# A change to a kernel

A Trainium2 kernel in Tile. Each change is traced through the code before it is run; then its result is given, and at the end why.

## The inputs

From the reference program:

~~~python
D_MODEL = 1024
BATCH = 1
SEQ = 256
DEPTH = 2
N_A_LAYERS = DEPTH // 2
N_B_LAYERS = DEPTH - N_A_LAYERS
PLE_DIM = 256
DN_ALPHA = (2.0 * DEPTH) ** 0.25
DN_BETA = (8.0 * DEPTH) ** -0.25
NORM_EPS = 1e-5
ML_HEADS = 8
ML_QK_DIM = D_MODEL // (2 * ML_HEADS)
ML_V_DIM = D_MODEL // ML_HEADS
ML_CHUNK = 64
ML_Q_END = ML_HEADS * ML_QK_DIM
ML_K_END = 2 * ML_HEADS * ML_QK_DIM
ML_V_END = ML_K_END + ML_HEADS * ML_V_DIM
ML_I_END = ML_V_END + ML_HEADS
ML_F_END = ML_I_END + ML_HEADS
ML_IN_COLS = ML_F_END + D_MODEL
MLA_HEADS = 8
MLA_NOPE_DIM = 128
MLA_ROPE_DIM = 64
MLA_V_DIM = 128
MLA_KV_RANK = 256
MLA_Q_RANK = 384
ROPE_THETA = 10000.0
ATTN_BLOCK = 128
PEER_HEADS = 8
PEER_N_KEYS = 128
PEER_N_EXPERTS = PEER_N_KEYS * PEER_N_KEYS
PEER_KEY_DIM = 256
PEER_HALF = PEER_KEY_DIM // 2
PEER_TOPK = 16
PEER_BLOCK = 128
DEPTH_2 = 1
RET_HEADS = 4
RET_QK_DIM = 128
RET_V_DIM = 256
RET_CHUNK = 128
RET_QK_W = RET_HEADS * RET_QK_DIM
RET_V_W = RET_HEADS * RET_V_DIM
def setup_inputs(seed=0):
    out = dict(first_inputs(seed))
    for name, value in second_inputs(seed + 1).items():
        if name != "x":
            out[name + "_2"] = value
    return out
def setup_inputs(seed=0):
    import zlib
    import numpy as np
    out = dict(_drawn_inputs(seed))
    spreads = {}
    factors = {'kv_norm_g': 4.924, 'b_q_norm_g': 6.532, 'na_rel_bias_2': 8.0, 'ffn2_post_norm_2': 3.654}
    for name, (base, spread) in spreads.items():
        noise = np.random.default_rng([zlib.crc32(name.encode()), seed]).standard_normal(out[name].shape)
        drawn = base * np.exp(spread * noise) if base else spread * noise
        out[name] = __import__('jax').numpy.asarray(drawn.astype(out[name].dtype))
    for name, factor in factors.items():
        out[name] = (out[name] * factor).astype(out[name].dtype)
    return out
~~~

## The kernel

This version passes the check below. Parts that the changes do not touch are left out, as marked.

~~~python
import math
from contextlib import ExitStack
import numpy as np
import concourse.bass as bass
import concourse.tile as tile
from concourse import mybir
F32 = mybir.dt.float32
F32R = mybir.dt.float32r
F16 = mybir.dt.float16
I32 = mybir.dt.int32
U32 = mybir.dt.uint32
AF = mybir.ActivationFunctionType
ALU = mybir.AluOpType
AX = mybir.AxisListType.X
PSUM = bass.MemoryType.PSUM
P = 128
D = 1024
S = 256
NT = S // P
KC = D // P
DEPTH = 2
ALPHA = (2.0 * DEPTH) ** 0.25
LN_EPS = 1e-5
RMS_EPS = 1e-6
NEG = -1e30
LOWEST = -3.0e38
H8 = 8
TOPK = 16
FF = 2816
UNIT = 1024
PI = math.pi
TAIL = 3
PLE_TAIL = 5
FF_TAIL = 6
PACE = 4
GATE_SCALE = 2.0 ** 15
def t_units(w):
    k, n = w.shape
    a = w.reshape(k // P, P, n // P, P).transpose(2, 1, 0, 3)
    return [u.reshape(P, -1) for u in a]
def n_units(w):
    return list(w.reshape(-1, P, w.shape[1]))
def k_units(w, per):
    k, n = w.shape
    a = w.reshape(k // P // per, per, P, n).transpose(0, 2, 1, 3)
    return [u.reshape(P, -1) for u in a]
def half_split(w, heads, dim):
    a = w.reshape(w.shape[0], heads, 2, dim // 2)
    return a[:, :, 0].reshape(w.shape[0], -1), a[:, :, 1].reshape(w.shape[0], -1)
def units_mlstm(i):
    w = i["a_w_in"][0]
    qk = t_units(w[:, :1024])
    og, wo = n_units(w[:, 2064:3088]), n_units(i["a_w_out"][0])
    v = n_units(w[:, 1024:2048])
    out = v[:ML_GATES] + k_units(w[:, 2048:2064], 8) + v[ML_GATES:] + [qk[0], qk[4]]
    for todo in ML_BESIDE:
        for what, n in todo:
            out += [qk[n], qk[4 + n]] if what == "qk" else [{"og": og, "wo": wo}[what][n]]
    return out + wo[KC - TAIL:] + n_units(i["ple_w_proj"][0])
ML_GATES = 5
ML_BESIDE = (
# ... lines 62 to 65 left out
def units_peer(i, layer):
    out = t_units(i["peer_w_q"][layer])
    u = i["peer_u"][layer].reshape(P, P, KC, P).transpose(0, 3, 2, 1)
    out += [b.reshape(P, -1) for b in u]
    return out + n_units(i["peer_v"][layer]) + n_units(i["ple_w_gate"][layer])
# ... lines 71 to 81 left out
    of = {
        "kn": kn,
        "qr": [q.reshape(3, P, 256).transpose(1, 0, 2).reshape(P, -1) for q in (q1, q2)],
        "qn": [qn[:, :, h].transpose(1, 0, 2).reshape(P, -1) for h in range(4)],
        "v": n_units(v),
        "wo": n_units(i["b_w_out"][0]),
# ... lines 88 to 91 left out
MLA_BESIDE = (
# ... lines 93 to 95 left out
FF_FIRST = 4
def ffn_order():
    nb = FF // P
    order, ready = [], list(range(FF_FIRST))
    for j in range(FF_FIRST, nb):
        order.append(("in", j))
        outs = [o for o in ready if o < nb - FF_TAIL][:2] if j > FF_FIRST else []
        order += [("out", o) for o in outs]
        ready = [o for o in ready if o not in outs] + [j]
    return order + [("out", o) for o in ready if o < nb - FF_TAIL]
def units_ffn(i, n):
    wi, wo = i[f"ffn{n}_w_in_2"][0], i[f"ffn{n}_w_out_2"][0]
    g, u, o = t_units(wi[:, :FF]), t_units(wi[:, FF:]), n_units(wo)
    c = FF_FIRST * P
    out = n_units(np.concatenate([wi[:, :c], wi[:, FF:FF + c]], 1))
    for what, j in ffn_order():
        out += [g[j], u[j]] if what == "in" else [o[j]]
    return out + o[-FF_TAIL:]
def units_mix(i):
    w = i["w_mix_in_2"][0]
    c = np.cumsum([0, 512, 512, 1024, 1024, 512, 512, 512, 1024, 1024])
    rq, rk, rv, rg, nq, nk, nv, g1, g2 = (w[:, c[j]:c[j + 1]] for j in range(9))
    out = n_units(rv)
    t = [t_units(x) for m in (rk, rq) for x in half_split(m, 4, 128)]
    for g in range(2):
        out += [t[0][g], t[1][g], t[2][g], t[3][g]]
    out += n_units(rg) + t_units(nk) + t_units(nq) + k_units(nv, 2)
    out += n_units(g1) + n_units(i["w_ret_out_2"][0]) + n_units(g2)
    return out + n_units(i["w_na_out_2"][0]) + n_units(i["w_mix_out_2"][0])
STAGES = ("mlstm", "peer0", "mla", "peer1", "ffn1", "mix", "ffn2")
def units_of(stage, i):
    if stage[:4] == "peer":
        return units_peer(i, int(stage[4]))
    if stage[:3] == "ffn":
        return units_ffn(i, int(stage[3]))
    return {"mlstm": units_mlstm, "mla": units_mla, "mix": units_mix}[stage](i)
def host_constants():
    f = np.float32
    a = np.arange(P)
    c = {}
    c["ident"] = np.eye(P, dtype=f)
    c["iota"] = np.tile(np.arange(P, dtype=f), (P, 1))
    c["after"] = (a[:, None] > a[None, :]).astype(f)
    c["upto"] = (a[:, None] <= a[None, :]).astype(f)
    c["causal"] = np.where(a[None, :] <= a[:, None], f(0), f(NEG)).astype(f)
    sel = np.zeros((H8, H8, P), f)
    sel[a[:H8], a[:H8]] = 1
    c["sel"] = sel.reshape(H8, H8 * P)
    inv = (np.float32(10000.0) ** (-np.arange(0, 64, 2, dtype=f) / f(64))).astype(f)
    c["inv_freq"] = np.tile(inv, 4)[:, None].copy()
    half = 64
    inv2 = (f(1) / (f(10000.0) ** np.linspace(0.0, 1.0, half, dtype=f))).astype(f)
    ang = (np.arange(S, dtype=f)[:, None] * inv2[None, :]).astype(f)
    c["ret_cos"] = np.tile(np.cos(ang).astype(f).T, (2, 1))
    c["ret_sin"] = np.tile(np.sin(ang).astype(f).T, (2, 1))
    t = np.arange(S, dtype=f)[None, :]
    s = np.arange(S, dtype=f)[:, None]
    c["ret_fwd"] = np.maximum(t - s, 0).astype(f)
    c["ret_bwd"] = np.maximum(s - t, 0).astype(f)
    return c
def na_bias(rel):
    q = np.arange(S)
    row, col = q // 64, q % 64
    ri = row[None, :] - row[:, None] + 7
    ci = np.clip(col[None, :] - col[:, None] + 15, 0, 30)
    start = np.clip(col - 8, 0, 48)
    inside = (col[None, :] >= start[:, None]) & (col[None, :] < start[:, None] + 16)
    flat = np.concatenate([rel.reshape(H8, -1), np.full((H8, 1), NEG, rel.dtype)], 1)
    at = np.where(inside, ri * 31 + ci, 15 * 31)
    return np.ascontiguousarray(flat[:, at])
class Ring:
    def __init__(self, size, new):
        self.size, self.new, self.units = size, new, []
class Stream:
    def __init__(self, k, pool, tag, size, widths, src, raw=3, parts=3):
        self.pool = pool
        self.k, self.tag, self.size, self.widths, self.src = k, tag, size, widths, src
        self.n, self.i, self.loaded, self.done, self.oldest = len(widths), 0, 0, 0, 0
        self.raw, self.ahead = raw, parts
        self.raws, self.parts = {}, {}
        self.on_pool, self.on_dma = set(), set()
        self.rings = [Ring(parts, lambda i: [self.tile(i, x, F32R, parts) for x in ("hi", "lo")])]
        self.start, self.until = 0, 0
    def tile(self, i, what, dt, bufs):
        return self.pool.tile([P, self.size], dt, tag=self.tag + what, name=f"{self.tag}{what}{i}", bufs=bufs)
    def extend(self, ring, until):
        self.rings = [self.rings[0], ring]
        self.start, self.until = self.i, until
        self.tail_at(until)
    def tail_at(self, i):
        self.on_pool.update(range(i, i + 2))
    def target(self):
        if self.i < self.until:
            return min(self.i + self.ahead + min((self.i - self.start) // PACE, self.rings[1].size), self.until + self.ahead)
        return self.i + self.ahead
    def load(self, i):
        t = self.tile(i, "raw", F32, self.raw)
        w = self.widths[i]
        self.k.nc.sync.dma_start(out=t[:, :w], in_=self.src[i, :, :w])
        self.raws[i] = t
    def ring(self, i):
        rings = self.rings[:1]
        if i < self.until:
            size = self.rings[1].size
            left = self.until - 1 - i
            if left < size:
                rings = self.rings[1:]
            elif left >= TAIL:
                rings = self.rings[::1 if left // size % 2 else -1]
        for r in rings:
            if len(r.units) < r.size or r.units[-r.size] < self.oldest:
                return r
    def prep(self, i, ring):
        k, w = self.k, self.widths[i]
        t = self.raws.pop(i)
        ring.units.append(i)
        hi, lo = ring.new(i)
        if i in self.on_dma:
            k.nc.scalar.mul(lo[:, :w], t[:, :w], -1.0)
            k.nc.scalar.copy(hi[:, :w], t[:, :w])
            k.nc.gpsimd.dma_start(out=lo[:, :w], in_=self.src[i, :, :w], accum_op=ALU.add)
        else:
            k.split(t[:, :w], hi[:, :w], lo[:, :w], pool=i in self.on_pool)
        self.parts[i] = (hi[:, :w], lo[:, :w])
    def fill(self):
        while self.done < min(self.n, self.target()):
            ring = self.ring(self.done)
            if ring is None:
                break
            self.load_ahead()
            self.prep(self.done, ring)
            self.done += 1
        self.load_ahead()
    def load_ahead(self):
        while self.loaded < min(self.n, self.done + self.raw):
            self.load(self.loaded)
            self.loaded += 1
    def next(self, hold=False):
        if not hold:
            self.oldest = self.i
        self.fill()
        self.i += 1
        return self.parts.pop(self.i - 1)
    def release(self):
        self.oldest += 1
        self.fill()
class Keys(Stream):
    def __init__(self, k, pool, layer, room):
        super().__init__(k, pool, "k", P, [P] * 16, None)
        self.room = room
        for i in range(0, 16, 4):
            c = slice(16 * layer + i, 16 * layer + i + 4)
            k.nc.scalar.dma_start(out=room[:, i:i + 4], in_=k.a["keys"][c].rearrange("i p n -> p i n"))
    def load(self, i):
        self.raws[i] = self.room[:, i]
class Net:
    def __init__(self, tc, ctx, ins, widths, out):
        self.tc, self.nc, self.a, self.out = tc, tc.nc, ins, out
        self.n = 0
        self.late = []
        self.gp = ctx.enter_context(tc.tile_pool(name="gp", bufs=1))
        self.dp = ctx.enter_context(tc.tile_pool(name="dp", bufs=1, space=bass.MemoryType.DRAM))
        self.pp = ctx.enter_context(tc.tile_pool(name="pp", bufs=1, space=PSUM))
        nc = self.nc
        self.w = Stream(self, ctx.enter_context(tc.tile_pool(name="wp", bufs=1)), "w", UNIT, sum(widths, []), ins["wst"])
        self.until = 0
        self.x = [self.gp.tile([P, D], F32, tag=f"x{i}", name=f"x{i}") for i in range(NT)]
        self.ident = self.gp.tile([P, P], F32, tag="ident", name="ident")
        self.mhalf = self.gp.tile([P, 16], F32, tag="mhalf", name="mhalf")
        nc.vector.memset(self.mhalf, -0.5)
        self.scratch = self.gp.tile([P, 1], F32, tag="scratch", name="scratch")
    def start(self, first, gain):
        nc = self.nc
        with self.tc.tile_pool(name="start", bufs=1) as pool:
            nc.scalar.copy(self.mhalf[:, :1], self.mhalf[:, 1:2])
            self.w.load_ahead()
            t = self.t(pool, [P, KC, S], "xTin")
            for k in range(0, KC, 2):
                nc.scalar.dma_start(out=t[:, k:k + 2], in_=self.a["xT"][:, k:k + 2])
# ... lines 275 to 282 left out
            else:
                self.load_x()
                g = self.bcast(pool, gain, D, "preg")
                for ti in range(NT):
                    self.pre_rms(pool, ti, g)()
            if first != STAGES[0]:
                if gain is None:
                    self.load_x()
    def expect(self, func):
        self.tc.keep_in_program_order(self.nc.scalar.activation(self.scratch, self.mhalf[:, :1], func))
    def more(self, pool, tail=TAIL, until=None):
        new = lambda i: [self.t(pool, [P, UNIT], f"more{x}", F32R, bufs=tail) for x in ("hi", "lo")]
        self.w.extend(Ring(tail, new), until or self.until)
    def in_order(self):
        return self.tc.manual_schedule(engines={mybir.EngineType.DVE})
    def load_x(self):
        for i in range(NT):
            self.load(self.x[i], self.a["x"][i * P:(i + 1) * P, :], self.nc.sync)
    def nm(self, s):
        self.n += 1
        return f"{s}_{self.n}"
    def t(self, pool, shape, tag, dt=F32, bufs=1):
        return pool.tile(shape, dt, tag=tag, name=self.nm(tag), bufs=bufs)
    def ps(self):
        return self.pp.tile([P, 512], F32, tag="ps", name=self.nm("ps"), bufs=4)
    def ac(self):
        return self.pp.tile([P, 512], F32, tag="acc", name=self.nm("acc"), bufs=4)
    def acc(self):
        return [[self.ac() for _ in range(2)] for _ in range(NT)]
    def load(self, out, in_, queue=None):
        d = (queue or self.nc.scalar).dma_start(out=out, in_=in_)
        if queue is self.nc.sync:
            self.tc.keep_in_program_order(d)
    def const(self, name, shape, pool):
        t = pool.tile(shape, F32, tag="c_" + name, name=self.nm("c_" + name), bufs=1)
        self.load(t, self.a[name])
        return t
    def bcast(self, pool, ap, n, tag, queue=None):
        t = self.t(pool, [P, n], tag)
        self.load(t, bass.AP(tensor=ap.tensor, offset=ap.offset, ap=[[0, P], [1, n]]), queue)
        return t
    def split(self, src, hi, lo, pool=False):
        self.nc.scalar.copy(hi, src)
        (self.nc.gpsimd if pool else self.nc.vector).tensor_tensor(lo, src, hi.bitcast(F32), op=ALU.subtract)
    def mm(self, ps, a, b, start, stop):
        mm = self.nc.tensor.matmul
        mm(ps, a[0], b[0], start=start, stop=False)
        mm(ps, a[0], b[1], start=False, stop=False)
        mm(ps, a[1], b[0], start=False, stop=stop)
    def new_xT(self, pool=None, tag="xT", chunks=KC, bufs=1):
        pool = pool or self.gp
        t = self.t(pool, [P, 2, chunks, S], tag, F32R, bufs=bufs)
        return t[:, 0], t[:, 1]
    def transpose_split(self, src, xT, ti, c0, n):
        nc = self.nc
        for g in range(0, n, 4):
            m = min(4, n - g)
            ps = self.ps()
            for j in range(m):
                nc.tensor.transpose(ps[:, j * P:(j + 1) * P], src[:, (g + j) * P:(g + j + 1) * P], self.ident)
            v = ps[:, :m * P].rearrange("p (c t) -> p c t", c=m)
            hi = xT[0][:, c0 + g:c0 + g + m, ti * P:(ti + 1) * P]
            lo = xT[1][:, c0 + g:c0 + g + m, ti * P:(ti + 1) * P]
            self.split(v, hi, lo)
    def rstd(self, pool, var, n, eps, more=None):
        t = self.t(pool, [P, n], "rstd", bufs=4)
        if more is None:
            self.nc.vector.tensor_scalar_add(t, var, float(eps))
        else:
            self.nc.vector.tensor_scalar(t, var, more, float(eps), op0=ALU.add, op1=ALU.add)
        self.nc.gpsimd.tensor_tensor(t, t, self.mhalf[:, :n], op=ALU.pow)
        return t
    def cols(self, ps, xT, unit, nk=KC):
        w = [u.rearrange("p (k c) -> p k c", k=nk) for u in unit]
        for k in range(nk):
            self.mm(ps[:, :S], (w[0][:, k], w[1][:, k]), (xT[0][:, k], xT[1][:, k]), k == 0, k == nk - 1)
    def cols_late(self, ps, xT, unit):
        mm = self.nc.tensor.matmul
        w = [u.rearrange("p (k c) -> p k c", k=KC) for u in unit]
        steps = [(0, k, part) for k in range(KC) for part in range(2)] + [(1, k, 0) for k in range(KC)]
        for n, (of, k, part) in enumerate(steps):
            mm(ps[:, :S], w[of][:, k], xT[part][:, k], start=n == 0, stop=n == len(steps) - 1)
    def rows(self, xT, nk=KC, done=None, before=False, then=None):
        acc = self.acc()
        n = nk - self.w.rings[1].size if done else nk
        if done:
            self.w.tail_at(self.w.i + nk)
        if before:
# ... lines 371 to 373 left out
        for k in range(TAIL if before else 0, n):
            self.rows_k(acc, xT, k, self.w.next(), k == 0, k == nk - 1)
        if done:
            self.rows_tail(acc, [(xT, k) for k in range(n, nk)], n == 0, done)
        return acc
    def rows_tail(self, acc, parts, start, done):
        n = len(parts)
        ws = [self.w.next(hold=j > 0) for j in range(n)]
        for ti in range(NT):
            steps = done(ti, acc[ti])
            for h in range(2):
                for j, (xT, k) in enumerate(parts):
                    self.rows_k(acc, xT, k, ws[j], start and j == 0, j == n - 1, (ti,), (h,))
                next(steps)
            if ti:
                self.late.pop(0)()
            self.late.append(next(steps))
        for _ in range(n):
            self.w.release()
    def flush(self):
        while self.late:
            self.late.pop(0)()
    def rows_head(self, acc, xT):
        ws = [self.w.next(hold=k > 0) for k in range(TAIL)]
        for ti in range(NT):
            if ti:
                self.flush()
            for k in range(TAIL):
                self.rows_k(acc, xT, k, ws[k], k == 0, False, (ti,))
                if ti == NT - 1:
                    self.w.release()
    def rows_k(self, acc, xT, k, w, start, stop, tiles=range(NT), halves=range(2)):
        mm = self.nc.tensor.matmul
        for ti in tiles:
            hi, lo = (x[:, k, ti * P:(ti + 1) * P] for x in xT)
            for a, b, first, last in ((hi, 0, start, False), (hi, 1, False, False), (lo, 0, False, stop)):
                for h in halves:
                    mm(acc[ti][h], a, w[b][:, h * 512:(h + 1) * 512], start=first, stop=last)
    def halves(self, t):
        return [t[:, :512], t[:, 512:]]
    def to_xT(self, ti, src):
        if ti == 0:
            self.xT = self.new_xT()
        for h, s in enumerate(self.halves(src)):
            self.transpose_split(s, self.xT, ti, 4 * h, 4)
    def layer_norm(self, pool, gb):
        nc = self.nc
        g, b = (self.halves(t) for t in gb)
        def done(ti, acc):
            x = self.x[ti]
            st = self.t(pool, [P, 2, 6], "lnst", bufs=2)
            for h, xh in enumerate(self.halves(x)):
                nc.vector.scalar_tensor_tensor(xh, xh, ALPHA, acc[h], op0=ALU.mult, op1=ALU.add)
                nc.vector.bn_stats(st[:, h], xh)
                yield
# ... lines 429 to 433 left out
            for h, xh in enumerate(self.halves(x)):
                nc.vector.scalar_tensor_tensor(xh, xh, r, b[h], op0=ALU.mult, op1=ALU.add)
            yield lambda: self.to_xT(ti, x)
        return done
    def pre_rms(self, pool, ti, g):
        nc = self.nc
        y = self.t(pool, [P, D], "rmsy", bufs=2)
        ms = self.t(pool, [P, 2], "rms2", bufs=4)
        for h, xh in enumerate(self.halves(self.x[ti])):
            nc.scalar.activation(self.halves(y)[h], xh, AF.Square, scale=1.0 / 32, accum_out=ms[:, h:h + 1])
        r = self.rstd(pool, ms[:, 0:1], 1, RMS_EPS, ms[:, 1:2])
        for h, xh in enumerate(self.halves(self.x[ti])):
            nc.vector.scalar_tensor_tensor(self.halves(y)[h], xh, r, self.halves(g)[h], op0=ALU.mult, op1=ALU.mult)
        return lambda: self.to_xT(ti, y)
    def post_rms(self, pool, g, factor, pre):
        nc = self.nc
        def done(ti, acc):
            x = self.x[ti]
            y = self.t(pool, [P, D], "posty", bufs=2)
# ... lines 453 to 469 left out
        new = lambda: self.t(pool, [P, n], self.nm("ls"))
# ... lines 471 to 485 left out
    def mlstm(self, gain):
        nc, v, tc = self.nc, self.nc.vector, self.tc
        mm = nc.tensor.matmul
        with tc.tile_pool(name="ml", bufs=1) as pool, self.in_order():
# ... lines 490 to 492 left out
            def values(ks):
                for k in ks:
                    self.rows_k(acc, self.xT, k, self.w.next(), k == 0, k == KC - 1)
# ... lines 496 to 508 left out
            values(range(ML_GATES, ML_GATES + 1))
            def rounded(src, shape, tag):
                t = self.t(pool, shape, tag, F32R)
                nc.scalar.copy(t, src)
                return t
            uptor = rounded(upto, [P, P], "uptor")
# ... lines 515 to 533 left out
            def keep_values():
                for ti in range(NT):
                    for h in range(2):
                        c = slice(h * 512, (h + 1) * 512)
                        self.split(acc[ti][h], vh[:, 0, ti, c], vh[:, 1, ti, c])
            def pair(j, between=None):
                for dst, scale in ((qT, 1.0), (kT, 0.125)):
                    ps = self.ps()
                    self.cols(ps, self.xT, self.w.next())
                    if between:
                        between()
                        between = None
                    nc.scalar.mul(dst[:, 0, j], ps[:, :S], scale)
                    v.scalar_tensor_tensor(dst[:, 1, j], ps[:, :S], scale, dst[:, 0, j].bitcast(F32), op0=ALU.mult, op1=ALU.subtract)
            pair(0, keep_values)
# ... lines 549 to 555 left out
            B = self.t(pool, [P, NT + 1, H8], "B")
            v.tensor_copy(B, ps[:, :24].rearrange("p (a b) -> p a b", a=NT + 1))
            B, own = B[:, :NT], B[:, ::2]
            spans = (slice(0, P), slice(P, P + S))
            at = self.t(pool, [H8, 384], "at")
            ps = self.ps()
            for n, (m, rc) in enumerate(((uptor, 0), (afterr, 0), (uptor, 1))):
                c = slice(n * P, (n + 1) * P)
                for part in range(2):
                    mm(ps[:H8, c], lfr[:, part, rc * 8:(rc + 1) * 8], m, start=part == 0, stop=part == 1)
                v.tensor_tensor(at[:, c], zT[:8, rc * P:(rc + 1) * P], ps[:H8, c], op=ALU.add if n == 1 else ALU.subtract)
            aT = self.t(pool, [H8, 2, 384], "aT", F32R)
            self.split(at, aT[:, 0], aT[:, 1])
# ... lines 569 to 571 left out
            def small(tag, n=NT):
                return self.t(pool, [P, n], tag, bufs=8)
            def s_decay(h):
# ... lines 575 to 579 left out
                for ti in range(NT):
                    v.tensor_reduce(m[:, ti:ti + 1], pd[:, spans[ti]], axis=AX, op=ALU.max)
                v.tensor_tensor(m, m, own[:, :, h], op=ALU.add)
                v.tensor_tensor(m, m, B[:, :, h], op=ALU.max)
                v.tensor_tensor(bias, own[:, :, h], m, op=ALU.subtract)
                wt = self.t(pool, [P, 384], "wt", bufs=4)
                for ti in range(NT):
# ... lines 587 to 608 left out
            def s_turn(h):
                wt, inv = st[h]
                ps = self.ps()
                for j in range(3):
                    nc.tensor.transpose(ps[:, j * P:(j + 1) * P], wt[:, j * P:(j + 1) * P], self.ident)
                PT = self.t(pool, [P, 2, 3 * P], "PT", F32R, bufs=3)
                self.split(ps[:, :3 * P], PT[:, 0], PT[:, 1])
                st[h] = PT, inv
# ... lines 617 to 638 left out
            def s_norm(h):
                y, r, inv = st[h]
                v.tensor_tensor(r, r, inv, op=ALU.mult)
                for ti in range(NT):
                    v.scalar_tensor_tensor(y[:, ti], y[:, ti], r[:, ti:ti + 1], gog[:, ti, h * P:(h + 1) * P], op0=ALU.mult, op1=ALU.mult)
            def s_keep(h):
                y, r, inv = st.pop(h)
                ps = self.ps()
                for ti in range(NT):
                    nc.tensor.transpose(ps[:, ti * P:(ti + 1) * P], y[:, ti], self.ident)
                self.split(ps[:, :S], hT[0][:, h], hT[1][:, h])
            acc = {}
            def beside(what, n):
# ... lines 652 to 656 left out
                xT = self.xT if what == "og" else hT
                self.rows_k(acc[what], xT, n, self.w.next(), n == 0, what == "og" and n == KC - 1)
                if what == "og" and n == KC - 1:
                    for ti in range(NT):
                        for h in range(2):
                            c = slice(h * 512, (h + 1) * 512)
                            nc.scalar.activation(gog[:, ti, c], acc[what][ti][h], AF.Sigmoid)
                    for ti in range(NT):
                        (nc.gpsimd if ti else v).tensor_tensor(gog[:, ti], gog[:, ti], hng, op=ALU.mult)
            stages = [lambda h: None, s_decay, s_scores, s_turn, s_out, s_norm, s_keep]
            self.w.on_pool.update(range(self.w.i + 12, self.w.i + 40))
            for step, todo in enumerate(ML_BESIDE):
                todo = list(todo)
# ... lines 670 to 675 left out
                if step == 10:
                    pT = self.split_pT(pool, pT)
                if step == 3:
                    gb = [self.bcast(pool, self.a[n][0, 0], D, n, queue=nc.sync) for n in ("ln_g", "ln_b")]
                for s in reversed(range(len(stages))):
                    if 0 <= step - s < H8:
                        stages[s](step - s)
                    if todo and s < 5:
                        beside(*todo.pop(0))
            self.rows_tail(acc["wo"], [(hT, k) for k in range(KC - TAIL, KC)], False, self.layer_norm(pool, gb))
            self.proj(pT)
    def topk16(self, rest, vals, idx, src):
        v, n = self.nc.vector, src.shape[-1]
        c = n / 960 + 0.07
        v.max(vals[:, :8], src)
        yield c
        v.max_index(idx[:, :8], vals[:, :8], src)
        yield c
        v.match_replace(rest[:, :n], vals[:, :8], src, LOWEST)
        yield c
        v.max(vals[:, 8:], rest[:, :n])
        yield c
        v.max_index(idx[:, 8:], vals[:, 8:], rest[:, :n])
        yield c
    def peer(self, layer, gain):
        nc, v, tc = self.nc, self.nc.vector, self.tc
        mm = nc.tensor.matmul
        with tc.tile_pool(name="pr", bufs=1) as pool:
            big = self.t(pool, [P, P, S], "big")
            front = ExitStack()
            proj = [self.room(big, n) for n in (10, 11)]
            for ti in range(NT):
                for h in range(2):
                    nc.scalar.copy(self.halves(proj[ti])[h], self.projected[ti][h])
            spill = []
            ip = front.enter_context(tc.tile_pool(name="ix", bufs=1))
            idx = [self.t(ip, [P, S], f"idx{n}", F16) for n in range(2)]
            gT = self.t(ip, [P, 2, S], "gT", F16)
            inner = ExitStack()
            tk = inner.enter_context(tc.tile_pool(name="tk", bufs=1))
            keys = Keys(self, tk, layer, big[:, 48:56].rearrange("p b t -> p (b t)").rearrange("p (i n) -> p i n", i=16))
            iota = self.t(tk, [P, P], "iota")
            nc.scalar.dma_start(out=iota, in_=self.a["iota"])
            ready = [0]
            steps = self.select(tk, big, ready, idx, gT, iota)
            self.w.on_dma.update(range(self.w.i + 16 + 1, self.w.i + 16 + P, 2))
            sc = self.scores_of(big)
            st = {}
            def s_query(hc):
                ps = self.ps()
                self.cols(ps, self.xT, self.w.next())
                q = self.t(tk, [P, 2, S], "q", F32R, bufs=2)
                self.split(ps[:, :S], q[:, 0], q[:, 1])
                spend(steps, 0.4)
                st[hc] = q, keys.next()
            def s_score(hc):
                q, w = st.pop(hc)
                ps = self.ps()
                for ti in range(NT):
                    c = slice(ti * P, (ti + 1) * P)
                    self.mm(ps[:, c], (q[:, 0, c], q[:, 1, c]), w, True, True)
                nc.scalar.copy(sc[:, :, hc], ps[:, :S].rearrange("p (i n) -> p i n", i=NT))
                ready[0] = hc + 1
                spend(steps, 0.5)
            now, late = {"last": None, "start": None}, []
            def block(b):
                ps = self.pp.tile([P, 512], F32, tag="acc", name=self.nm("ub"), bufs=4)
                self.cols_late(ps, self.xT, self.w.next())
                gates, start = now["gates"], now["start"]
                if start is not None:
                    gates.upto(b - 1, Gates.STEPS / (P - 2 - start))
                elif spend(steps, 1.8):
                    inner.close()
                    gates.pool = inner.enter_context(tc.tile_pool(name="gt", bufs=1))
                    now["start"] = b
                if b == P - 2:
                    gates.rest(b - 1)
                self.joins(late)
                if now["last"]:
                    self.activate(big, gates, late, *now["last"])
                now["last"] = b, ps
            def s_first(i):
                s_query(i) if i < 16 else block(i - 16)
            waits = self.x + proj
            def s_second(i):
                if i < 16:
                    s_score(i)
                if 1 <= i <= 4:
                    spill.append(self.spill(waits[i - 1]))
                if i == 8:
                    now["gates"] = Gates(self, big, idx, gT, iota)
            with self.in_order():
                skew([s_first, lambda i: None, s_second], 18)
                for b in range(2, P):
                    block(b)
            gates = now["gates"]
            WB = 4
            W = {0: [self.t(self.gp, [P, WB, S], f"x{p}", F32R) for p in range(2)]}
# ... lines 774 to 779 left out
            vp = front.enter_context(tc.tile_pool(name="vp", bufs=1))
            self.more(vp, 1, self.until - KC)
            acc = self.acc()
            Ws = self.t(self.gp, [P, 2, 2, WB, S], "xT", F32R)
            n = P // WB
            def s_split(g):
                W[g] = [Ws[:, g % 2, p] for p in range(2)]
                self.split(big[:, g * WB:(g + 1) * WB], *W[g])
            def s_out(g):
                for j in range(WB):
                    b = g * WB + j
                    self.rows_k(acc, W[g], j, self.w.next(), b == 0, b == P - 1)
            for g in range(n - 1):
                s_split(g + 1)
                s_out(g)
                if g == 2:
                    gb = [self.bcast(vp, self.a[x][layer, 1], D, x, nc.gpsimd) for x in ("ln_g", "ln_b")]
                    self.x = [self.gp.tile([P, D], F32, tag=f"x{i}", name=self.nm("x")) for i in range(NT)]
                    for ti in range(NT):
                        nc.gpsimd.dma_start(out=self.x[ti], in_=spill[ti])
            parts = [(W[n - 1], j) for j in range(WB)]
            for j in range(WB - TAIL):
# ... lines 802 to 805 left out
    def spill(self, t):
        out = self.dp.tile([P, D], F32, tag=self.nm("sp"), name=self.nm("sp"))
        self.nc.sync.dma_start(out=out, in_=t)
        return out
    def room(self, big, n):
        return big[:, 4 * n:4 * n + 4].rearrange("p b t -> p (b t)")
    def proj(self, pT):
        acc = self.acc()
        ws = [self.w.next(hold=k > 0) for k in range(2)]
        for ti in range(NT):
            for k in range(2):
                self.rows_k(acc, pT, k, ws[k], k == 0, k == 1, (ti,))
        self.flush()
        self.w.release()
        self.projected = acc
    def load_pT(self, pool, layer):
        src = self.t(pool, [P, 2, S], "pin")
        self.load(src, self.a["pT"][layer], self.nc.sync)
        return src
    def split_pT(self, pool, src):
        pT = self.new_xT(pool, "pT", 2)
        self.tc.keep_in_program_order(self.nc.scalar.copy(pT[0], src))
        self.nc.vector.tensor_tensor(pT[1], src, pT[0].bitcast(F32), op=ALU.subtract)
        return pT
    def scores_of(self, big):
        return big[:, P - 16:, :].rearrange("p b t -> p (b t)").rearrange("p (i h n) -> p i h n", i=NT, h=16)
    def activate(self, big, gates, late, b, ps):
        nc = self.nc
        t0 = gates.tokens if gates else 0
        if t0:
            y = self.t(gates.pool, [P, S], "gl", bufs=2)
            nc.scalar.activation(y[:, :t0], ps[:, :t0], AF.Gelu)
            late.append((big[:, b, :t0], y[:, :t0]))
        if t0 < S:
            nc.scalar.activation(big[:, b, t0:], ps[:, t0:S], AF.Gelu)
    def joins(self, late):
        while late:
            dst, y = late.pop()
            self.nc.vector.tensor_tensor(dst, y, dst, op=ALU.mult)
    def select(self, tk, big, ready, idx, gT, iota):
# ... lines 846 to 853 left out
        for h in range(H8):
            while ready[0] < 2 * h + 2:
                yield None
            for ti in range(NT):
# ... lines 858 to 863 left out
                v.tensor_tensor(cand, vals[:, 0].unsqueeze(2).to_broadcast([P, 16, 16]),
                                vals[:, 1].unsqueeze(1).to_broadcast([P, 16, 16]), op=ALU.add)
                yield 0.4
                yield from self.topk16(rest, tv[:, ti, h], tp[:, ti, h], cand.rearrange("p a b -> p (a b)"))
        for ti in range(NT):
# ... lines 869 to 873 left out
            for c in range(2):
# ... lines 875 to 889 left out
                for h in range(0, H8, 4):
                    v.tensor_reduce(o[:, h:h + 4], hits[:, h:h + 4], axis=AX, op=ALU.add)
                    yield 1.1
            z = self.t(tk, [P, H8], "z8")
            v.tensor_reduce(z, e, axis=AX, op=ALU.add)
            v.reciprocal(z, z)
            v.tensor_tensor(e, e, z.unsqueeze(2).to_broadcast([P, H8, 16]), op=ALU.mult)
# ... lines 897 to 902 left out
            for n in range(2):
                nc.scalar.copy(idx[n][:, c], ps[:, n * P:(n + 1) * P])
            nc.scalar.mul(gT[:, 0, c], ps[:, 2 * P:3 * P], GATE_SCALE)
            v.scalar_tensor_tensor(gT[:, 1, c], ps[:, 2 * P:3 * P], GATE_SCALE, gT[:, 0, c], op0=ALU.mult, op1=ALU.subtract)
            yield 0.8
    def ple(self, gain, proj):
        nc, v = self.nc, self.nc.vector
        with self.tc.tile_pool(name="ple", bufs=1) as pool:
# ... lines 911 to 913 left out
            def loads():
                nonlocal pre
                for ti in range(NT):
                    nc.sync.dma_start(out=pp[ti], in_=proj[ti])
                if gain is not None:
                    pre = self.bcast(pool, gain, D, "preg", nc.sync)
            def done(ti, acc):
                sg = self.t(pool, [P, D], "sg", bufs=2)
                x = self.x[ti]
                for h, s in enumerate(self.halves(sg)):
                    nc.scalar.activation(s, acc[h], AF.Sigmoid)
                    v.tensor_tensor(s, s, self.halves(pp[ti])[h], op=ALU.mult)
                    v.tensor_tensor(self.halves(x)[h], self.halves(x)[h], s, op=ALU.add)
                    yield
                yield self.pre_rms(pool, ti, pre) if pre is not None else (lambda: self.to_xT(ti, x))
            self.rows(self.xT, KC, done, True, loads)
    def rope_tables(self, pool):
        nc, v = self.nc, self.nc.vector
# ... lines 932 to 945 left out
        c3 = float(np.float32(2 * PI - c1 - c2))
        v.scalar_tensor_tensor(r, kk, -c1, ang, op0=ALU.mult, op1=ALU.add)
        v.scalar_tensor_tensor(r, kk, -c2, r, op0=ALU.mult, op1=ALU.add)
        v.scalar_tensor_tensor(r, kk, -c3, r, op0=ALU.mult, op1=ALU.add)
        lim = 3.1415925
        v.tensor_scalar(r, r, lim, -lim, op0=ALU.min, op1=ALU.max)
        v.tensor_scalar_mul(ab, r, -1.0)
        v.tensor_tensor(ab, ab, r, op=ALU.max)
        v.tensor_scalar(ab, ab, -1.0, PI / 2, op0=ALU.mult, op1=ALU.add)
        yield
        nc.scalar.activation(sin, r, AF.Sin)
        nc.scalar.activation(cos, ab, AF.Sin)
        yield
    def rotate(self, pool, p1, p2, cos, sin, o1, o2):
        v = self.nc.vector
        a, b, c, d = (self.t(pool, [P, S], f"rot{n}", bufs=2) for n in range(4))
        v.tensor_tensor(a, p1, cos, op=ALU.mult)
        v.tensor_tensor(b, p2, sin, op=ALU.mult)
        v.tensor_tensor(a, a, b, op=ALU.subtract)
        v.tensor_tensor(c, p1, sin, op=ALU.mult)
        v.tensor_tensor(d, p2, cos, op=ALU.mult)
        v.tensor_tensor(c, c, d, op=ALU.add)
        self.split(a, *o1)
        self.split(c, *o2)
    def softmax(self, pool, tiles):
        nc, v = self.nc, self.nc.vector
        mx, sm = (self.t(pool, [P, NT], x, bufs=4) for x in ("smx", "ssm"))
        for i, s in enumerate(tiles):
            v.tensor_reduce(mx[:, i:i + 1], s, axis=AX, op=ALU.max, negate=True)
            nc.scalar.activation(s, s, AF.Exp, bias=mx[:, i:i + 1], accum_out=sm[:, i:i + 1])
        v.reciprocal(sm, sm)
        for i, s in enumerate(tiles):
            v.tensor_scalar_mul(s, s, sm[:, i:i + 1])
    def mla(self, gain):
        nc, v, tc = self.nc, self.nc.vector, self.tc
        with tc.tile_pool(name="mla", bufs=1) as pool:
            self.more(pool)
            inner = ExitStack()
            early = inner.enter_context(tc.tile_pool(name="early", bufs=1))
# ... lines 985 to 992 left out
                def part(u, unit, ti):
                    w = [x.rearrange("p (k c) -> p k c", k=per) for x in unit]
                    c = slice(ti * P, (ti + 1) * P)
                    for j in range(per):
                        k = u * per + j
                        self.mm(ps[ti][:, :n], (xT[0][:, k, c], xT[1][:, k, c]), (w[0][:, j], w[1][:, j]), k == 0, k == KC - 1)
# ... lines 999 to 1038 left out
            def up(out, h, nk, xT, w, j, ps=None):
                ps = ps or self.ps()
                for k in range(nk):
                    self.mm(ps[:, :S], (w[0][:, k, j], w[1][:, k, j]), (xT[0][:, k], xT[1][:, k]), k == 0, k == nk - 1)
                if out is not None:
                    self.split(ps[:, :S], out[:, 0, h], out[:, 1, h])
                return ps[:, :S]
# ... lines 1046 to 1072 left out
            late = inner.enter_context(tc.tile_pool(name="late", bufs=1))
# ... lines 1074 to 1093 left out
            def s_soft(h):
                self.softmax(late, [st[h][:, c] for c in spans])
            def s_turn(h):
                s = st[h]
                ps = self.ps()
                for j in range(3):
                    nc.tensor.transpose(ps[:, j * P:(j + 1) * P], s[:, j * P:(j + 1) * P], self.ident)
                PT = self.t(late, [P, 2, 3 * P], "PT", F32R, bufs=3)
                self.split(ps[:, :3 * P], PT[:, 0], PT[:, 1])
                st[h] = PT
            def s_out(h):
                PT = st.pop(h)
                po = self.ps()
                hc = slice(h * P, (h + 1) * P)
                self.mm(po[:, :S], (vh[:, 0, 0, hc], vh[:, 1, 0, hc]), (PT[:, 0, :S], PT[:, 1, :S]), True, False)
                self.mm(po[:, P:S], (vh[:, 0, 1, hc], vh[:, 1, 1, hc]), (PT[:, 0, S:], PT[:, 1, S:]), False, True)
                self.split(po[:, :S], oT[0][:, h], oT[1][:, h])
# ... lines 1111 to 1128 left out
    def ffn(self, n, gain):
        nc, v, tc = self.nc, self.nc.vector, self.tc
        with tc.tile_pool(name="ffn", bufs=1) as pool:
            self.more(pool, FF_TAIL)
            hT = {}
            def s_in(j):
                pg, pu = self.ps(), self.ps()
                for p in (pg, pu):
                    self.cols(p, self.xT, self.w.next())
                sl = self.t(pool, [P, S], "sl", bufs=2)
                nc.scalar.activation(sl, pg[:, :S], AF.Silu)
                v.tensor_tensor(sl, pu[:, :S], sl, op=ALU.mult)
                t = self.new_xT(pool, "hT", 1, FF_TAIL + 1)
                self.split(sl, t[0][:, 0], t[1][:, 0])
                hT[j] = t, 0
            def s_first(acc):
                t = self.new_xT(pool, "hT4", FF_FIRST)
                for ti in range(NT):
                    sl = self.t(pool, [P, FF_FIRST * P], "sl4", bufs=2)
                    nc.scalar.activation(sl, acc[ti][0], AF.Silu)
                    v.tensor_tensor(sl, acc[ti][1], sl, op=ALU.mult)
                    self.transpose_split(sl, t, ti, 0, FF_FIRST)
                hT.update({j: (t, j) for j in range(FF_FIRST)})
# ... lines 1152 to 1165 left out
    def mix(self, gain):
        nc, v, tc = self.nc, self.nc.vector, self.tc
        with tc.tile_pool(name="mix", bufs=1) as pool:
            self.more(pool)
            y = self.t(pool, [P, NT, D], "ret_y")
            nqk = self.t(pool, [P, 2, 2, 4, S], "nqk", F32R)
            with tc.tile_pool(name="ret", bufs=1) as rp:
                self.retention(rp, y, nqk)
            post = self.bcast(pool, self.a["mix_post_norm_2"], D, "postg", nc.gpsimd)
            pre = self.bcast(pool, gain, D, "preg", nc.gpsimd) if gain is not None else None
            with tc.tile_pool(name="na", bufs=1) as np_:
                self.neighborhood(np_, y, nqk, self.post_rms(pool, post, 1.0, pre))
    def retention(self, pool, y, nqk):
# ... lines 1179 to 1223 left out
        def s_scores(h):
            pb = slice(64 * (h % 2), 64 * (h % 2) + 64)
            f = self.t(pool, [P, NT, S], "stf", bufs=2)
            for si in range(NT):
                c = slice(si * P, (si + 1) * P)
                ps = self.ps()
                for half in range(2):
                    self.mm(ps[:, :S], [rT[pb, 0, h // 2, half, p, c] for p in range(2)], [rT[pb, 1, h // 2, half, p] for p in range(2)], half == 0, half == 1)
                v.scalar_tensor_tensor(f[:, si], ps[:, :S], scale, dec[:, h, si * S:(si + 1) * S], op0=ALU.mult, op1=ALU.mult)
            ST = self.t(pool, [P, 2, NT, S], "ST", F32R, bufs=2)
            self.split(f, ST[:, 0], ST[:, 1])
            st[h] = ST
        def s_out(h):
            ST = st.pop(h)
# ... lines 1238 to 1251 left out
        def s_beside(h):
            for j in (2 * h, 2 * h + 1):
                ps = self.ac()
                self.cols(ps, xT, self.w.next())
                m, c = divmod(j, 4)
                self.split(ps[:, :S], nqk[:, m, 0, c], nqk[:, m, 1, c])
        skew([s_scores, s_beside, s_out], 4)
    def neighborhood(self, pool, y, nqk, done):
# ... lines 1260 to 1264 left out
        def load_bias(h):
            if h < H8:
                bias[h] = self.t(pool, [P, NT, S], "nb", bufs=3)
                self.load(bias[h], self.a["na_bias"][h].rearrange("(i p) k -> p i k", p=P), nc.gpsimd)
        load_bias(0)
        load_bias(1)
        ps = [self.ac() for _ in range(NT)]
# ... lines 1272 to 1301 left out
        def s_scores(h):
            load_bias(h + 2)
            pb = slice(64 * (h % 2), 64 * (h % 2) + 64)
            s = self.t(pool, [P, NT, S], "ns", bufs=4)
            ps = self.ps()
            for ti in range(NT):
                c = slice(ti * P, (ti + 1) * P)
                self.mm(ps[:, ti * S:(ti + 1) * S], [qT[pb, p, h // 2, c] for p in range(2)], [kT[pb, p, h // 2] for p in range(2)], True, True)
            flat = lambda t: t.rearrange("p i k -> p (i k)")
            v.scalar_tensor_tensor(flat(s), ps, 0.125, flat(bias.pop(h)), op0=ALU.mult, op1=ALU.add)
            st[h] = s
        def s_soft(h):
            self.softmax(pool, [st[h][:, ti] for ti in range(NT)])
        def s_turn(h):
            s = st[h]
            ps = self.ps()
            for si in range(NT):
                for ti in range(NT):
                    nc.tensor.transpose(ps[:, (si * 2 + ti) * P:(si * 2 + ti + 1) * P], s[:, ti, si * P:(si + 1) * P], self.ident)
            PT = self.t(pool, [P, 2, 512], "nPT", F32R, bufs=3)
            self.split(ps, PT[:, 0], PT[:, 1])
            st[h] = PT
        def s_out(h):
            PT = st.pop(h)
            po = self.ps()
            pair, half = slice(h // 2 * P, (h // 2 + 1) * P), slice(64 * (h % 2), 64 * (h % 2) + 64)
            for si in range(NT):
                self.mm(po[:, :S], (vh[:, 0, si, pair], vh[:, 1, si, pair]), [PT[:, p, si * S:(si + 1) * S] for p in range(2)], si == 0, si == 1)
            self.split(po[half, :S], oT[0][half, h // 2], oT[1][half, h // 2])
# ... lines 1331 to 1340 left out
        def merge(ti, acc):
            for h in range(2):
                c = slice(h * 512, (h + 1) * 512)
                v.tensor_tensor(sg[:, ti, c], sg[:, ti, c], acc[h], op=ALU.mult)
                v.tensor_tensor(merged[:, ti, c], merged[:, ti, c], sg[:, ti, c], op=ALU.add)
                yield
            yield lambda: self.transpose_split(merged[:, ti], mT, ti, 0, KC)
        self.rows(oT, 4, merge)
        self.rows(mT, KC, done, True)
def skew(stages, n):
    for step in range(n + len(stages) - 1):
        for s in reversed(range(len(stages))):
            if 0 <= step - s < n:
                stages[s](step - s)
class Gates:
    TB = 8
    TJ = 4
    MADE = S // TB
    GROUPS = S // TJ
    STEPS = GROUPS + 3
    def __init__(self, k, big, idx, g, iota):
        self.k, self.big, self.idx, self.g = k, big, idx, g
        x0 = k.t(k.gp, [P, self.TB // 2 + 1, P, 2], "x0", F16)
        self.iota, self.q = x0[:, self.TB // 2], x0[:, :self.TB // 2]
        k.nc.scalar.copy(self.iota, iota.unsqueeze(2).to_broadcast([P, P, 2]))
        self.pool = None
        self.tokens, self.n, self.owed = 0, 0, 0.0
        self.made, self.ps = {}, {}
    def make(self, m):
        k, tt, n = self.k, self.k.nc.vector.tensor_tensor, self.TB // 2
        t = slice(m * self.TB, (m + 1) * self.TB)
        hot = k.t(self.pool, [P, 3, n, P, 2], "hot", F16, bufs=2)
        iota = self.iota.unsqueeze(1).to_broadcast([P, n, P, 2])
        on = lambda x: x[:, t].rearrange("p (a b) -> p a b", a=n).unsqueeze(2).to_broadcast([P, n, P, 2])
        tt(hot[:, 0], iota, on(self.idx[1]), op=ALU.is_equal)
        tt(self.q, iota, on(self.idx[0]), op=ALU.is_equal)
        for p in range(2):
            tt(hot[:, 1 + p], self.q, on(self.g[:, p]), op=ALU.mult)
        self.made[m] = hot
    def product(self, g):
        k, mm = self.k, self.k.nc.tensor.matmul
        hot = self.made[g * self.TJ // self.TB]
        ps = k.ps()
        for j in range(self.TJ):
            m, odd = divmod((g * self.TJ + j) % self.TB, 2)
            for p in range(2):
                mm(ps[:, j * P:(j + 1) * P], hot[:, 0, m, :, odd], hot[:, 1 + p, m, :, odd], start=p == 0, stop=p == 1)
        self.ps[g] = ps
    def join(self, g, blocks, done):
        nc, TJ = self.k.nc, self.TJ
        t = slice(g * TJ, (g + 1) * TJ)
        ps = self.ps[g].rearrange("p (t b) -> p b t", t=TJ)
        dst = self.big[:, :blocks, t] if done else self.big[:, blocks:, t]
        if done and blocks:
            nc.vector.scalar_tensor_tensor(dst, ps[:, :blocks], 1.0 / GATE_SCALE, dst, op0=ALU.mult, op1=ALU.mult)
        if not done:
            if blocks < P:
                nc.scalar.mul(dst, ps[:, blocks:], 1.0 / GATE_SCALE)
            self.tokens = (g + 1) * TJ
            self.ps.pop(g)
# ... lines 1401 to 1415 left out
    def upto(self, blocks, rate):
        self.owed += rate
        while self.owed >= 1:
            self.step(blocks)
            self.owed -= 1
    def rest(self, blocks):
        while self.tokens < S:
            self.step(blocks)
def spend(steps, budget):
    while budget > 0:
        c = next(steps, False)
        if c is False:
            return True
        if c is None:
            return False
        budget -= c
    return False
def emit(tc, ctx, ins, widths, out, stages=STAGES):
    net = Net(tc, ctx, ins, widths, out)
    gains = [ins[f"{s}_pre_norm_2"] if s in ("ffn1", "mix", "ffn2") else None for s in (*stages, None)]
# ... lines 1436 to 1449 left out
    units = [units_of(s, i) for s in stages]
    widths = [[u.shape[1] for u in us] for us in units]
    units = sum(units, [])
# ... lines 1453 to 1473 left out
def kernel(**inputs):
    import concourse.bacc as bacc
    from concourse.bass_utils import run_bass_kernel_spmd
    arrays, widths = host_arrays(inputs)
    nc = bacc.Bacc("TRN2", target_bir_lowering=False, num_devices=1)
    ins = {n: nc.dram_tensor(f"in_{n}", a.shape, mybir.dt.from_np(a.dtype), kind="ExternalInput").ap() for n, a in arrays.items()}
    out = nc.dram_tensor("out_0_dram", (S, D), F32, kind="ExternalOutput").ap()
    with tile.TileContext(nc) as tc, ExitStack() as ctx:
        emit(tc, ctx, ins, widths, out)
    r = run_bass_kernel_spmd(nc, [{f"in_{n}": a for n, a in arrays.items()}], core_ids=[0])
    return r.results[0]["out_0_dram"].reshape(1, S, D)
~~~

## The check

Each version is built for the chip and then run in the instruction-level simulator with its race detector on. The run must end, and the outputs must be finite and agree with the reference within bounds. A version can fail by a data race, a semaphore race, a deadlock, NaN or inf, wrong values, a read of memory that it has not written, or a refusal by the build. The simulator fills memory that was never written with NaN and refuses most reads of bytes that still belong to an earlier tile. Tile gives a tile its slot at its first write; tiles of one tag take their slots in the order in which the code first writes them, while other ready work may be reordered; a deadlock over slots is found when the kernel is built. The race detector takes semaphore waits and drains, with what follows from them, as order. Queue order serves between TensorE's matmuls and transposes, except in the row-tile case below; on another engine it does not order a compute instruction's write after an earlier compute instruction's read, whatever the distance. It also counts as data races, when nothing orders them, two engines on one PSUM bank and 32-partition quadrant, reads included; two matmuls from different row tiles of one tiling mode into one bank and quadrant; and two Pool instructions in which different Q7 cores both read or both write the same 16 partitions, the cores being counted from each operand's start partition. A wait on an engine's compute instruction covers its earlier compute instructions. Most reads of SBUF or PSUM bytes last written under another tensor's name are refused, padding included.

## Change 1, to the kernel above

~~~diff
--- before.py
+++ after.py
@@ -176,15 +176,20 @@
         self.on_pool, self.on_dma = set(), set()
         self.rings = [Ring(parts, lambda i: [self.tile(i, x, F32R, parts) for x in ("hi", "lo")])]
         self.start, self.until = 0, 0
+        self.spare, self.spared = None, range(0)
     def tile(self, i, what, dt, bufs):
         return self.pool.tile([P, self.size], dt, tag=self.tag + what, name=f"{self.tag}{what}{i}", bufs=bufs)
     def extend(self, ring, until):
         self.rings = [self.rings[0], ring]
         self.start, self.until = self.i, until
         self.tail_at(until)
+    def lend(self, ring, units):
+        self.spare, self.spared = ring, units
     def tail_at(self, i):
         self.on_pool.update(range(i, i + 2))
     def target(self):
+        if self.i + self.ahead in self.spared:
+            return self.i + self.ahead + 1
         if self.i < self.until:
             return min(self.i + self.ahead + min((self.i - self.start) // PACE, self.rings[1].size), self.until + self.ahead)
         return self.i + self.ahead
@@ -195,7 +200,9 @@
         self.raws[i] = t
     def ring(self, i):
         rings = self.rings[:1]
-        if i < self.until:
+        if i in self.spared:
+            rings = rings + [self.spare]
+        elif i < self.until:
             size = self.rings[1].size
             left = self.until - 1 - i
             if left < size:
@@ -718,7 +725,10 @@
             nc.scalar.dma_start(out=iota, in_=self.a["iota"])
             ready = [0]
             steps = self.select(tk, big, ready, idx, gT, iota)
-            self.w.on_dma.update(range(self.w.i + 16 + 1, self.w.i + 16 + P, 2))
+            self.w.on_dma.update(range(self.w.i + 16 + 1, self.w.i + 16 + P, 3))
+            first = self.w.i + 16
+            lent = lambda i: [self.t(self.gp, [P, UNIT], f"x{n}", F32R) for n in range(2)]
+            self.w.lend(Ring(1, lent), range(first, first + P - 8))
             sc = self.scores_of(big)
             st = {}
             def s_query(hc):
~~~

### Trace

1. The diff hunk by hunk.
 - `Stream.__init__` gains `self.spare, self.spared = None, range(0)`: Python state only.
 - `lend(ring, units)` stores a ring and a range of unit indices.
 - `target()` returns `self.i + self.ahead + 1` when `self.i + self.ahead in self.spared`, so the lead grows from 3 units to 4.
 - `ring(i)` offers `rings[:1] + [self.spare]` for units in the range, and the old branch becomes `elif`.
 - In `peer`, `on_dma` goes from stride 2 to stride 3.
 - In `peer`, `lent` makes tiles [P, 1024] F32R in `self.gp` under tags `x0` and `x1`, one buffer each. `lend` passes a `Ring(1, lent)` for units `first` to `first + 119`, with `first = self.w.i + 16`.

2. Default state. With `spared = range(0)`, `self.i + self.ahead in self.spared` is false and `i in self.spared` is false. The stages before the first `peer` call therefore behave as before. `Keys` inherits the same defaults through `super().__init__`, and nothing lends to it. This place closes on `range(0)`.

3. Size and legality of the lent tiles. UNIT 1024 at 4 bytes is 4096 bytes per partition. `self.x[i]` under the same tags is [P, D] F32, also 4096 bytes, and `W[0]` is [P, 4, 256] F32R, again 4096. The slots do not grow. The writers of `hi` and `lo` are ScalarE, VectorE (or Pool) and a GpSimd accumulate DMA into SBUF, just as for the ordinary ring tiles. The Trainium skill ties an accumulate during DMA to SWDGE, and `k.nc.gpsimd.dma_start(..., accum_op=ALU.add)` is issued from GpSimd. No fault here.

4. Stride of `on_dma`. Counting relative to the peer start, the units are now 17, 20, 23, up to 143 exclusive. The others take `k.split`, whose subtract runs on VectorE unless the unit is in `on_pool`. This moves work to VectorE. Both branches write all of `hi[:, :w]` and `lo[:, :w]` before `self.parts[i]` is handed over, so no byte is left unwritten.

5. When is the spare ring first taken? The indices are relative to the peer start, and `s_query(i)` calls `self.w.next()` once for each i from 0 to 15.
 - At `self.i = 12`: 12 + 3 = 15 is not in the range starting at 16, so the target is 15 (any old `until` region ended with the preceding stage as far as the printed lines show). Units 12, 13, 14 occupy `rings[0]`, size 3.
 - At `self.i = 13`: `oldest = 13`, and 16 is in `spared`, so the target is 17. Unit 15: `rings[0].units[-3]` is 12, below 13, so the main ring takes it. Unit 16: `units[-3]` is now 13, not below 13, so the main ring refuses; the spare has `len(r.units) = 0 < 1` and is returned.
 - `prep(16, spare)` calls `lent(16)`: `hi` under tag `x0`, `lo` under tag `x1`. 16 is not in `on_dma` (17, 20, ...), so `k.split` follows: `nc.scalar.copy(hi, src)`, then the subtract into `lo`, which reads `hi`.
 Hence the first write to a lent `x0` tile is emitted in `s_query(13)`, at step 13 of `skew`.

6. Who else uses tag `x0` in `gp`? `self.x[0]`, then `Gates.__init__`: `x0 = k.t(k.gp, [P, self.TB // 2 + 1, P, 2], "x0", F16)`, then `W[0]`, then the new `self.x`. All have one buffer. `self.x[0]` is read for the last time by `spill.append(self.spill(waits[i - 1]))` at `s_second(1)`, step 3. `Gates` is built in `s_second(8)`. With stages `[s_first, lambda, s_second]`, `s_second(8)` runs at step 10, and its constructor writes the tile at once: `k.nc.scalar.copy(self.iota, ...)`. Step 10 precedes step 13, so the order for slot `x0` is: old x, the Gates tile, then the lent `hi` of unit 16.

7. How long does the Gates tile live? `self.iota, self.q` are slices of it. Every `make(m)` reads `iota`, writes `self.q` and reads it again; there are `MADE = 32` of these. They are reached only through `gates.upto` or `gates.rest`. `upto` runs only when `start is not None`, and `start` is set in `block(b)` after `spend(steps, 1.8)` has exhausted `select`. `rest` runs at `b == P - 2`. So every `make` is emitted after block 0's matmuls, and the tile's last accessor falls far on in the block loop. The interior of `step` is left out, but `make` is the only printed writer of `self.made`, which `product` reads for all 64 groups, and `rest` loops until `self.tokens` reaches 256.

8. Can the lent tile obtain its slot before those makes run? Slot `x0` is released only after all accessors of the Gates tile. So `nc.scalar.copy(hi, ...)` of unit 16 must wait for `make(31)`. Meanwhile the subtract for unit 16 reads `hi.bitcast(F32)`. Unless unit 16 is in `on_pool`, it sits on VectorE, and the whole loop is inside `with self.in_order():`, which is `manual_schedule(engines={mybir.EngineType.DVE})`. VectorE then keeps code order, with this subtract ahead of every `make`. The circle is: copy waits for the last make; the make waits behind the subtract on VectorE; the subtract waits for the copy.

9. Could `on_pool` break that circle? The printed additions are `tail_at` pairs at stage boundaries and `range(self.w.i + 12, self.w.i + 40)` inside `mlstm`; none visibly reaches peer unit 16. If one did, a second path remains. Block 0's `cols_late` reads unit 16, and TensorE accumulates it into `ps`. `activate` writes `big[:, 0, ...]` from that `ps`. After `start`, `join(..., done=True)` multiplies `big[:, :blocks, t]`, blocks below the current one, block 0 included. Those joins are VectorE work in code order, interleaved with the remaining makes, and they need block 0's activation. The last make still cannot run.

10. Could reordering save it, with the lent tile written before the Gates tile? Tiles of one tag are first written in the order in which the code writes them, so step 10 comes before step 13 regardless of readiness. Even with the opposite order for unit 16, the spare would be taken again: at `self.i = 17` its last unit 16 is below `oldest` 17, and the four-unit target again sends a unit there while Gates is alive.

11. The `x1` half. Tag `x1` is held by `self.x[1]` until `spill` at `s_second(2)`, step 4; Gates does not use `x1`. That slot is free in time, so the shortage is in `x0` alone. The later `W[0]` and reloaded `self.x` come after the blocks and are never reached.

12. Weighing. Nothing else found fails earlier: sizes, engines and written bytes hold. The slot cycle on `x0` follows from printed lines on every schedule, in the first `peer` call. A deadlock over slots is found when the kernel is built, so the forecast is that the build stops reporting a deadlock, with the ScalarE copy of unit 16 into the lent `x0` tile waiting on the Gates tile that later VectorE work still needs.

Verdict before the run: it deadlocks (chance of passing: 3 in 100).

### Result

The version deadlocked.

~~~text
DeadlockException: Deadlock detected!
Tile x0_330_2342 (needed by I-2344, InstTensorCopy from kernel.py::332) is waiting for a slot of tag 'x0' of pool 'gp' (bufs=1); all of that tag's slots are held by x0_319_2180.
Tile wraw55_2400 (needed by I-2401, InstDMACopy from kernel.py::199) is waiting for a slot of tag 'wraw' of pool 'wp' (bufs=3); all of that tag's slots are held by wraw51_2238, wraw53_2340, wraw54_2346.
Tile ps_341_2479 (needed by I-2480, InstMatmult from kernel.py::336) is waiting for a slot of tag 'ps' of pool 'pp' (bufs=4); all of that tag's slots are held by ps_329_2335, ps_336_2394, ps_338_2431, ps_339_2442.
Tile q_340_2473 (needed by I-2474, InstTensorCopy from kernel.py::332) is waiting for a slot of tag 'q' of pool 'tk' (bufs=2); all of that tag's slots are held by q_332_2372, q_337_2426.
If the tiles on a line above must be live at the same time, raise bufs= for their tag or give some of them another tag.
  line 1491, in kernel: with tile.TileContext(nc) as tc, ExitStack() as ctx:
~~~

## Trying a fix

Steps 6 to 8 found this cycle. In the message's first line, x0_330_2342 is unit 16's lent `hi`, needed by I-2344, the copy in `split`. Holder x0_319_2180 is the tile made when `Gates` is built; later VectorE makes keep it live. The other waits follow.

~~~diff
--- before.py
+++ after.py
@@ -758,4 +758,5 @@
                     inner.close()
                     gates.pool = inner.enter_context(tc.tile_pool(name="gt", bufs=1))
+                    gates.number()
                     now["start"] = b
                 if b == P - 2:
@@ -1371,10 +1372,13 @@
     def __init__(self, k, big, idx, g, iota):
         self.k, self.big, self.idx, self.g = k, big, idx, g
-        x0 = k.t(k.gp, [P, self.TB // 2 + 1, P, 2], "x0", F16)
-        self.iota, self.q = x0[:, self.TB // 2], x0[:, :self.TB // 2]
-        k.nc.scalar.copy(self.iota, iota.unsqueeze(2).to_broadcast([P, P, 2]))
         self.pool = None
         self.tokens, self.n, self.owed = 0, 0, 0.0
         self.made, self.ps = {}, {}
+    def number(self):
+        k = self.k
+        raw = k.t(self.pool, [P, S], "gl", bufs=2)
+        k.nc.scalar.dma_start(out=raw[:, :P], in_=k.a["iota"])
+        self.iota = k.t(self.pool, [P, P, 2], "iota2", F16)
+        k.nc.scalar.copy(self.iota, raw[:, :P].unsqueeze(2).to_broadcast([P, P, 2]))
     def make(self, m):
         k, tt, n = self.k, self.k.nc.vector.tensor_tensor, self.TB // 2
@@ -1384,7 +1388,7 @@
         on = lambda x: x[:, t].rearrange("p (a b) -> p a b", a=n).unsqueeze(2).to_broadcast([P, n, P, 2])
         tt(hot[:, 0], iota, on(self.idx[1]), op=ALU.is_equal)
-        tt(self.q, iota, on(self.idx[0]), op=ALU.is_equal)
+        tt(hot[:, 2], iota, on(self.idx[0]), op=ALU.is_equal)
         for p in range(2):
-            tt(hot[:, 1 + p], self.q, on(self.g[:, p]), op=ALU.mult)
+            tt(hot[:, 1 + p], hot[:, 2], on(self.g[:, p]), op=ALU.mult)
         self.made[m] = hot
     def product(self, g):
~~~

With the `Gates` tile off `x0`, unit 16 waits only for the spilled old x. `hot[:, 2]` holds the one-hot until the second product overwrites it in place, so `q` needs no room. Only 512 bytes of `iota2` join `gt`, after `tk` closes; `raw` borrows a `gl` slot. Remaining risks are the total with left-out tiles, a left-out use of `q`, and a hidden fault in the lent ring. They look modest. Chance of passing: 80 in 100.

The patched version passed the check.

The run confirms that the build ends and the check passes without the `Gates` tile on `x0`; the patched version was not run on a chip. The patch cures the fault. The lent ring and stride 3 stay; `iota2` is ready only once `gt` exists, and it costs one more load and 512 bytes. The forecast's "unit 16 waits only for the spilled old x" is false: its copy also waits for its raw load.

## Why change 1 failed

By the check's text, tiles of one tag are first written in code order. With one buffer, a later tile gets the slot only when the holder's last use is over. Before the change nothing printed asked for `x0` between `Gates` and `W[0]`, which is made after the block loop. No subtract queued ahead of the makes therefore needed that slot, and VectorE's code order did no harm.

On a chip. The build stops while the instructions are being ordered, so no program exists and nothing reaches a chip.

The trace in hindsight. Steps 6 to 8 decided it and hold. Step 4 is false in "up to 143 exclusive": `range(self.w.i + 16 + 1, self.w.i + 16 + P, 3)` ends before 144, and 17 + 3·42 = 143 is a member; the verdict does not use it. Step 9's doubt about `on_pool` likely closes in code: 11 units precede `ML_BESIDE`, so that range should end at unit 50, while 35 mLSTM units put peer unit 16 at 51. Both counts lean on left-out lines. Step 9's second path rests partly on the left-out interior of `step`. Step 10's refill at `self.i = 17` recounts as unit 20; with `Gates` off `x0`, the patched version can refill the spare there.

To carry over. When a change lends a one-buffer tag to another tile, list every tile of that tag in code order and check that no use of the holder waits, for instance through data, through another slot or through an engine kept in code order, on work that needs the borrowed tile.
